# A change to a kernel

A Trainium2 kernel in raw Bass. Each change is traced through the code before it is run; then its result is given, and at the end why.

## The inputs

From the reference program:

~~~python
D_MODEL = 2048
BATCH = 1
SEQ = 512
DEPTH = 1
CHUNK = 64
D_MIX = D_MODEL
ATTN_WIDTH = D_MIX // 2
SSD_WIDTH = D_MIX - ATTN_WIDTH
ATTN_HEAD_DIM = 128
ATTN_Q_HEADS = ATTN_WIDTH // ATTN_HEAD_DIM
ATTN_KV_HEADS = 2
ROPE_THETA = 500000.0
ROPE_PARTIAL_DIV = 4
IDX_HEADS = 16
IDX_HEAD_DIM = 64
IDX_TOPK_MAX = 256
Q_BLOCK = 128
SSD_HEAD_DIM = 64
SSD_HEADS = SSD_WIDTH // SSD_HEAD_DIM
SSD_GROUPS = 4
SSD_HEADS_PER_GROUP = SSD_HEADS // SSD_GROUPS
SSD_STATE = 128
SSD_CONV = 4
SSD_CHUNK = CHUNK
SSD_XBC_WIDTH = SSD_WIDTH + 2 * SSD_GROUPS * SSD_STATE
DEEPNORM_ALPHA = (2.0 * DEPTH) ** 0.25
DEEPNORM_BETA = (8.0 * DEPTH) ** -0.25
LN_EPS = 1e-5
RMS_EPS = 1e-5
IN_WIDTHS = (
    ATTN_Q_HEADS * ATTN_HEAD_DIM,
    ATTN_KV_HEADS * ATTN_HEAD_DIM,
    ATTN_KV_HEADS * ATTN_HEAD_DIM,
    ATTN_WIDTH,
    IDX_HEADS * IDX_HEAD_DIM,
    IDX_HEAD_DIM,
    IDX_HEADS,
    SSD_WIDTH,
    SSD_XBC_WIDTH,
    SSD_HEADS,
)
IN_TOTAL = sum(IN_WIDTHS)
VALUE_COL = 2
def setup_inputs(seed=0):
    out = dict(first_inputs(seed))
    for name, value in second_inputs(seed + 1).items():
        if name != "x":
            out[name + "_2"] = value
    return out
def setup_inputs(seed=0):
    import zlib
    import numpy as np
    out = dict(_drawn_inputs(seed))
    spreads = {}
    factors = {'conv_b': 7.585,
     'ln_b': 3.834,
     'norm1_g_2': 5.291,
     'gm_norm_g_2': 8.0,
     'gm_bs_2': 4.269,
     'q_norm_g_2': 8.0,
     'k_norm_g_2': 8.0,
     'out_norm_g_2': 6.091,
     'norm2_g_2': 4.954,
     'b_group_2': 8.0,
     'b_route_2': 8.0}
    for name, (base, spread) in spreads.items():
        noise = np.random.default_rng([zlib.crc32(name.encode()), seed]).standard_normal(out[name].shape)
        drawn = base * np.exp(spread * noise) if base else spread * noise
        out[name] = __import__('jax').numpy.asarray(drawn.astype(out[name].dtype))
    for name, factor in factors.items():
        out[name] = (out[name] * factor).astype(out[name].dtype)
    return out
~~~

## The kernel

This version passes the check below. Parts that the changes do not touch are left out, as marked.

~~~python
import concourse.bass as bass
from concourse import mybir
from contextlib import ExitStack
import numpy as np
F32 = mybir.dt.float32
I32 = mybir.dt.int32
ALU = mybir.AluOpType
ACT = mybir.ActivationFunctionType
AX = mybir.AxisListType
P = 128
S = 512
D = 2048
TT = S // P
KD = D // P
BLK = 64
NE, NG, EPG, DE = 32, 4, 8, 256
NBLK = 48
QH, KVH, DH = 8, 2, 128
IH, ID = 16, 64
TOPK = 128
SG, SR, SP_ = 4, 4, 64
ALPHA = 2.0 ** 0.25
NEG = -1e30
OUT_OF_REACH = -3.3e38
TAKEN = -3.4e38
C_Q, C_K, C_ZA, C_QI, C_KI, C_Z, C_XBC, C_DT = 0, 1024, 1536, 2560, 3584, 3664, 4688, 6736
# ... lines 27 to 30 left out
    def rope(rot, theta=500000.0):
        half = rot // 2
        inv = np.float32(theta) ** (-np.arange(half, dtype=np.float32) * np.float32(2.0) / np.float32(rot))
        ang = (tok[:, :, None] * inv.astype(np.float32)[None, None, :]).astype(np.float32)
        c, s = np.cos(ang.astype(np.float64)), np.sin(ang.astype(np.float64))
        return (np.concatenate([c, c], -1).reshape(P, -1), np.concatenate([s, -s], -1).reshape(P, -1))
# ... lines 37 to 54 left out
    at, cols, out = 0, {}, []
    for name, a in parts.items():
        a = np.ascontiguousarray(a).astype(np.float32)
        cols[name] = (at, at + a.shape[1])
# ... lines 59 to 61 left out
CONST, COLS = host_constants()
class Steps:
    def __init__(self, eng, own):
        self.eng, self.own, self.n, self.last, self.counts = eng, own, 0, None, {}
    def do(self, ins, sem=None, value=None):
        if sem is None:
            self.n += 1
            ins.then_inc(self.own, 1)
            self.last = (self.own, self.n)
        else:
            if value is None:
                value = self.counts[sem.name] = self.counts.get(sem.name, 0) + 1
            ins.then_inc(sem, 1)
            self.last = (sem, value)
    def settle(self):
        self.eng.wait_ge(*self.last)
def program(nc, a, out):
    ctx = ExitStack()
    with ctx:
        def sb(name, shape, dt=F32):
            return ctx.enter_context(nc.sbuf_tensor(name, shape, dt))
        sems = {}
        def sem(name):
            if name not in sems:
                sems[name] = ctx.enter_context(nc.semaphore(name))
            return sems[name]
        RX = sb("RX", [P, 8192])
        RH = sb("RH", [P, 8192])
        RM = sb("RM", [P, 8192])
        RW = sb("RW", [P, 8192])
        RA = sb("RA", [P, 10240])
        RG = sb("RG", [P, 6144])
        cst = sb("cst", [P, CONST.shape[1]])
        C = {k: cst[:, i:j] for k, (i, j) in COLS.items()}
        ident = C["ident"]
        ps = [ctx.enter_context(nc.psum_tensor(f"bank{i}", [P, 512], F32)) for i in range(8)]
        X = RX[:, :].rearrange("p (k t) -> p k t", k=KD)
        H = RH[:, :].rearrange("p (t d) -> p t d", t=TT)
        Hx = RH[:, :].rearrange("p (t q k) -> p t k q", t=TT, k=KD)
        M = RM[:, :].rearrange("p (k t) -> p k t", k=KD)
        W = RW[:, :].rearrange("p (s k n) -> p s k n", s=4, k=4)
        macc = RG[:, 0:2048]
        mring = RG[:, 2048:6144].rearrange("p (s n) -> p s n", s=2)
        xs = RH[:, 0:4096].rearrange("p (t e) -> p t e", t=TT)
        bfm = RH[:, 4096:6144].rearrange("p (g t) -> p g t", g=SG)
        cfm = RH[:, 6144:8192].rearrange("p (g t) -> p g t", g=SG)
        btm = RA[:, 0:2048].rearrange("p (t e) -> p t e", t=TT)
        SL = RA[:, 2048:4096].rearrange("p (s t) -> p s t", s=4)
        CV = RA[:, 4096:5120].rearrange("p (s t) -> p s t", s=2)
        xdt = RA[:, 2048:4096].rearrange("p (s e) -> p s e", s=2)
        xdd = RA[:, 4096:6144].rearrange("p (s e) -> p s e", s=2)
        Hst = RA[:, 6144:7168]
        Dm = RA[:, 7168:8192].rearrange("p (s r l) -> p s r l", s=2, r=SR)
        Mt = RA[:, 8192:9216].rearrange("p (s r l) -> p s r l", s=2, r=SR)
        GT = RA[:, 9216:9472].rearrange("p (s l) -> p s l", s=2)
        t1 = RA[:, 9472:9728]
        t2 = RA[:, 9728:9984]
        Z = RM[:, 0:4096].rearrange("p (t e) -> p t e", t=TT)
        qT = RH[:, 0:4096].rearrange("p (h t) -> p h t", h=QH)
        qiT = RH[:, 4096:8192].rearrange("p (h t) -> p h t", h=QH)
        kT = RA[:, 0:1024].rearrange("p (h t) -> p h t", h=KVH)
        kiT = sb("kiT", [P, S])[:, :]
        V = RA[:, 1536:2560].rearrange("p (t e) -> p t e", t=TT)
        SC = RA[:, 2560:3072]
        BIAS = RA[:, 3072:3584]
        R = RA[:, 3584:4608].rearrange("p (s n) -> p s n", s=2)
        Pb = RA[:, 4608:6656].rearrange("p (h n) -> p h n", h=4)
        T = RA[:, 4608:6656].rearrange("p (t n) -> p t n", t=TT)
        PT = RA[:, 6656:8704].rearrange("p (k n) -> p k n", k=4)
        RT = RA[:, 6656:7680].rearrange("p (s n) -> p s n", s=2)
        TK = RA[:, 8704:9216].rearrange("p (t n) -> p t n", t=TT)
# ... lines 133 to 135 left out
        XN = RM[:, :].rearrange("p (t d) -> p t d", t=TT)
        XNx = RM[:, :].rearrange("p (t q k) -> p t k q", t=TT, k=KD)
        VA = RA[:, 0:2048].rearrange("p (t e) -> p t e", t=TT)
        UA = RA[:, 2048:4096].rearrange("p (t e) -> p t e", t=TT)
        T2 = RA[:, 4096:6144].rearrange("p (t e) -> p t e", t=TT)
        V2 = RA[:, 6144:8192].rearrange("p (t e) -> p t e", t=TT)
        SQ = RA[:, 8192:10240].rearrange("p (t e) -> p t e", t=TT)
        qT2 = RM[:, 0:2048].rearrange("p (h t) -> p h t", h=4)
        kT2 = RM[:, 2048:4096].rearrange("p (h t) -> p h t", h=4)
        Y = RM[:, 4096:8192].rearrange("p (t e) -> p t e", t=TT)
        yT = RX[:, 0:4096].rearrange("p (k t) -> p k t", k=8)
        off = [0, 512, 896, 1152]
        TRI = 1280
        SPall, ATall, EAall = ([RX[:, b + TRI * w:b + TRI * (w + 1)] for w in range(2)] for b in (0, 2 * TRI, 4 * TRI))
        def tri(part, j):
            return part[:, off[j]:off[j] + S - P * j]
        YSQ = RX[:, 4096:8192].rearrange("p (t e) -> p t e", t=TT)
# ... lines 153 to 165 left out
        SM = sb("SM", [P, TT, 96])
        dtb = sb("dtb", [P, 16])
        alog = sb("alog", [P, 16])
        dsk = sb("dsk", [P, 16])
        convw = sb("convw", [P, 64])
        packrow = sb("packrow", [108, P])
        pack = sb("pack", [P, 108])
        dtx = RA[:, 9984:10048].rearrange("p (t h) -> p t h", t=TT)
        dmx = RA[:, 10048:10112].rearrange("p (t h) -> p t h", t=TT)
        dna = RA[:, 10112:10176].rearrange("p (t h) -> p t h", t=TT)
        dt_ = sb("dt_", [P, TT, 16])
        dtA = sb("dtA", [P, TT, 16])
        ea = alog
        acum = sb("acum", [P, TT, 16])
        tot = sb("tot", [P, TT, 16])
        dec = sb("dec", [P, TT, 16])
        eac = sb("eac", [P, TT, 16])
        cdec = sb("cdec", [P, TT, 16])
        ss = sb("ss", [P, 32])
        rs = sb("rs", [P, 32])
        wi = sb("wi", [P, TT, 16])
# ... lines 187 to 193 left out
        MV = sb("MV", [P, 6, KD])
# ... lines 195 to 203 left out
        WS = RG[:, 2560:3072].rearrange("p (g t) -> p g t", g=4)
        WR = RG[:, 3072:3648].rearrange("p (k e) -> p k e", k=KD)
        br = sb("br", [P, 36])
        L = RA[:, 6144:6288].rearrange("p (t e) -> p t e", t=TT)
# ... lines 208 to 222 left out
        EM = RA[:, 6768:6896].rearrange("p (t e) -> p t e", t=TT)
# ... lines 224 to 233 left out
        IDX = [sb(f"IDX{u}", [BLK, 1], I32) for u in range(2)]
        gates_d = nc.dram_tensor("gates_d", (2, D), F32, kind="Internal").ap()
        xn2_d = nc.dram_tensor("xn2_d", (S, D), F32, kind="Internal").ap()
        slot_d = nc.dram_tensor("slot_d", ((NBLK + 2) * BLK, 1), I32, kind="Internal").ap()
        ys_d = nc.dram_tensor("ys_d", (NBLK * BLK, D), F32, kind="Internal").ap()
# ... lines 239 to 261 left out
        def plan(key, b):
            use[key] = (b, times[b])
            times[b] += 1
        aux = [0]
        def plan_aux(key):
            plan(key, 4 + aux[0] % 4)
            aux[0] += 1
        def posts(c):
            kind = chunks[c][0]
            i = c - first[kind]
            if kind == "xbc":
                return [("T", c, j) for j in range(4)] if i < 3 else []
            if kind == "small":
                return [("T", c, 0)]
            if kind in ("q", "qi", "q2", "k2"):
                return [("T", c, j) for j in range(4)]
            if kind == "kv":
                return [("T", c, j) for j in range(2)]
            return []
        MODSUM = {3 * (v + 1): v for v in range(6)}
        STAGES = [list(range(0, 7)), list(range(7, 14)), list(range(14, 18)), list(range(18, 23)), list(range(23, 27))]
        SBJ = [(h, j) for h in range(4) for j in range(4)]
# ... lines 284 to 338 left out
        def filled(eng, key):
            b, n = use[key]
            eng.wait_ge(bank_full[b], n + 1)
            return ps[b]
        def freed(key):
            b, n = use[key]
            return bank_free[b], n + 1
        phase = {k: sem("phase_" + k) for k in ("pe", "act", "dve", "pool", "sp")}
        phases = {k: 0 for k in phase}
        def barrier(eng, me, who=("pe", "act", "dve")):
            eng.sem_inc(phase[me], 1)
            phases[me] += 1
            for o in who:
                if o != me:
                    eng.wait_ge(phase[o], phases[me])
        small_landed = sem("small_landed")
        x_landed = sem("x_landed")
# ... lines 356 to 361 left out
        SMALL = []
        N_SMALL = 17
        PH_MOE = 10
        block = ctx.enter_context(nc.Block())
        def bcast_row(row):
            return row.partition_broadcast(P)
        @block.sync
        def _(sp):
# ... lines 370 to 390 left out
            for c, q in loads:
# ... lines 392 to 404 left out
                if n == 4:
                    for dst, src in SMALL[1:]:
                        sp.dma_start(dst, src).then_inc(small_landed, 16)
            sp.wait_ge(sem("routed"), 1)
            for me in ("pe", "act", "dve"):
                sp.wait_ge(phase[me], PH_MOE)
            blocks = sp.value_load(nbi[0:1, 0:1], min_val=1, max_val=NBLK)
            wgv = a["w_gate_2"][0].rearrange("e (p k) n -> e p k n", k=KD)
            wuv = a["w_up_2"][0].rearrange("e (p k) n -> e p k n", k=KD)
            wdv = a["w_down_2"][0].rearrange("e (m p) n -> e p m n", p=P)
            with sp.Fori(0, NBLK // 2) as i:
                with sp.If(i * 2 < blocks):
                    for u in range(2):
# ... lines 418 to 422 left out
                        sp.dma_start(WDt[u], wdv[e]).then_inc(sem(f"wd_landed{u}"), 16)
        @block.gpsimd
        def _(pool):
            st = Steps(pool, sem("pool_done"))
            st.do(nc.gpsimd.memset(zidx[:, :], 0))
            st.settle()
            pool.dma_start(slot_d.rearrange("(p n) o -> p (n o)", p=P), zidx[:, :]).then_inc(sem("idx_cleared"), 16)
            wm = a["w_mod_2"].rearrange("(p k) n -> p k n", k=KD)
            for s in range(6 * KD):
                v, kt = divmod(s, KD)
                if s >= 2:
                    pool.wait_ge(mod_used, s - 1)
                if s == 75:
                    for me in ("pe", "act", "dve"):
                        pool.wait_ge(phase[me], 3)
                    st.do(nc.gpsimd.memset(RX[:, 0:D], 0.0))
                    st.settle()
                    spare = ys_d[16 * BLK:, :].rearrange("(n p) d -> p n d", p=P)
                    pool.dma_start(spare, RX[:, 0:D].unsqueeze(1).to_broadcast([P, (NBLK - 16) * BLK // P, D])).then_inc(sem("ys_cleared"), 16)
                pool.dma_start(mring[:, s % 2, :], wm[:, kt, v * D:(v + 1) * D]).then_inc(mod_landed[s % 2], 16)
            pool.wait_ge(sem("routed"), 1)
            pool.wait_ge(sem("idx_cleared"), 16)
            for k in range(2):
                for tt in range(TT):
                    pool.indirect_dma_start(out=slot_d, out_offset=bass.IndirectOffsetOnAxis(ap=sli[:, k, tt:tt + 1], axis=0),
                                            in_=toki[:, tt:tt + 1], in_offset=None).then_inc(sem("idx_stored"), 16)
            pool.wait_ge(sem("idx_stored"), 128)
            pool.wait_ge(sem("xn_stored"), 16)
            for me in ("pe", "act", "dve"):
                pool.wait_ge(phase[me], PH_MOE)
            blocks = pool.value_load(nbi[0:1, 0:1], min_val=1, max_val=NBLK)
            slot_rows = slot_d.rearrange("(b s) o -> b s o", s=BLK)
            def gather(block, w, before):
                pool.wait_ge(sem(f"t_done{w}"), before + 1)
                pool.dma_start(IDX[w][:, :], slot_rows[block]).then_inc(sem(f"id_landed{w}"), 16)
                pool.wait_ge(sem(f"id_landed{w}"), before * 16 + 16)
                pool.sem_inc(sem("pool_passed"), 1)
                pool.indirect_dma_start(out=xg[w], out_offset=None, in_=xn2_d,
                                        in_offset=bass.IndirectOffsetOnAxis(ap=IDX[w][:, 0:1], axis=0)).then_inc(sem(f"xg_landed{w}"), 16)
# ... lines 462 to 466 left out
            for me in ("act", "dve", "pe"):
                pool.wait_ge(phase[me], PH_MOE + 1)
            for tt in range(TT):
                if tt >= 2:
                    pool.wait_ge(sem("picked_used"), tt - 1)
                for k in range(2):
                    pool.indirect_dma_start(out=picked[tt % 2][k], out_offset=None, in_=ys_d,
                                            in_offset=bass.IndirectOffsetOnAxis(ap=sli[:, k, tt:tt + 1], axis=0)).then_inc(sem(f"picked_landed{tt % 2}"), 16)
        @block.tensor
        def _(pe):
            def claim(key):
                b, n = use[key]
                if n:
                    pe.wait_ge(bank_free[b], n)
                return ps[b]
            def full(ins, key):
                ins.then_inc(bank_full[use[key][0]], 1)
                last[0] = (bank_full[use[key][0]], use[key][1] + 1)
            last = [None]
            def bar():
                pe.wait_ge(*last[0])
                barrier(pe, "pe")
            def transposes(key, srcs):
                bk = claim(key)
                for n, src in enumerate(srcs):
                    ins = nc.tensor.transpose(bk[0:src.shape[1], n * P:n * P + src.shape[0]], src, ident[0:src.shape[0], 0:src.shape[0]])
                full(ins, key)
# ... lines 494 to 518 left out
            def mod_sum(v):
                bk = claim(("mod", v))
                pe.wait_ge(mod_ready, v + 1)
                for kt in range(KD):
                    ins = nc.tensor.matmul(bk[:, kt:kt + 1], macc[:, kt:D:KD], C["ones"][:, 0:1], start=True, stop=True)
                full(ins, ("mod", v))
            def post(c):
                kind = chunks[c][0]
                i = c - first[kind]
                for key in posts(c):
# ... lines 529 to 536 left out
                    elif kind in ("q2", "k2"):
                        pe.wait_ge(sem("norm_ready"), 2 if kind == "k2" else 1)
                        transposes(key, [T2[:, tt, j * P:(j + 1) * P] for tt in range(TT)])
                    else:
                        pe.wait_ge(sem("rope_ready"), c - first["q"] + 1)
                        transposes(key, [T[:, tt, j * P:(j + 1) * P] for tt in range(TT)])
            def stage(n):
                for c in STAGES[n]:
                    project(c)
                    if c in MODSUM:
                        mod_sum(MODSUM[c])
                    if c > STAGES[n][0]:
                        post(c - 1)
                post(STAGES[n][-1])
# ... lines 551 to 553 left out
            for kt in range(KD):
                transposes(("xT", kt), [Hx[:, tt, kt, :] for tt in range(TT)])
            pe.wait_ge(small_landed, 16 * N_SMALL)
            transposes("pack", [packrow[0:102, :]])
            pe.wait_ge(xT_dve, 8)
# ... lines 559 to 561 left out
            bk = claim("cum")
            pe.wait_ge(sem("dtA_ready"), 1)
            flat = dtA[:, :, :].rearrange("p t h -> p (t h)")
            nc.tensor.matmul(bk[:, 0:64], C["upto"], flat, start=True, stop=True)
            full(nc.tensor.matmul(bk[:, 64:128], C["ones"], flat, start=True, stop=True), "cum")
            def ssd_front(i):
                c, g = divmod(i, SG)
                bk = claim(("G", i))
                full(nc.tensor.matmul(bk[:, 0:P], bfm[:, g, c * P:(c + 1) * P], cfm[:, g, c * P:(c + 1) * P], start=True, stop=True), ("G", i))
                bk = claim(("AC", i))
                for r in range(SR):
                    ins = nc.tensor.matmul(bk[:, r * P:(r + 1) * P], dtA[:, c, 4 * g + r:4 * g + r + 1].to_broadcast([P, P]), C["upto"],
                                           start=True, stop=True)
                full(ins, ("AC", i))
            def ssd_back(i):
                c, g = divmod(i, SG)
                bk = claim(("Y", i))
                pe.wait_ge(sem("decay_ready"), i + 1)
                for r in range(SR):
                    h = 4 * g + r
                    ins = nc.tensor.matmul(bk[:, r * 64:(r + 1) * 64], Mt[:, i % 2, r, :], xdt[:, c % 2, h * 64:(h + 1) * 64], start=True, stop=True)
                if c:
                    pe.wait_ge(sem("state_ready"), i - 3)
                    ins = nc.tensor.matmul(bk[:, 256:512], cfm[:, g, c * P:(c + 1) * P], Hst[:, g * 256:(g + 1) * 256], start=True, stop=True)
                full(ins, ("Y", i))
                if i < 12:
                    bk = claim(("ST", i))
                    full(nc.tensor.matmul(bk[:, 0:256], btm[:, c, g * P:(g + 1) * P], xdd[:, c % 2, g * 256:(g + 1) * 256], start=True, stop=True), ("ST", i))
            ssd_front(0)
            for i in range(16):
# ... lines 592 to 638 left out
            def scores(h):
                for j in range(4):
                    bk = claim(("Z", h, j))
                    n = S - P * j
                    full(nc.tensor.matmul(bk[:, 0:n], kT2[:, h, j * P:(j + 1) * P], qT2[:, h, j * P:S], start=True, stop=True), ("Z", h, j))
            def log_a(h):
                pe.wait_ge(sem("fail_ready"), h + 1)
                for j in range(4):
                    bk = ps[use["Z", h, j][0]]
                    n = S - P * j
                    for jj in range(j, 4):
                        nc.tensor.matmul(bk[:, (jj - j) * P:n], C["neg_from"] if jj == j else C["neg_ones"], tri(SPall[h % 2], jj),
                                         start=False, stop=False, skip_group_check=True)
                    ins = nc.tensor.matmul(bk[:, 0:P], ident, C["not_before"], start=False, stop=True, skip_group_check=True)
                    ins.then_inc(sem("log_a_ready"), 1)
            def values(h):
                pe.wait_ge(sem("a_ready"), h + 1)
                bk = claim(("O", h))
                for i in range(TT):
                    for j in range(i + 1):
                        ins = nc.tensor.matmul(bk[:, i * P:(i + 1) * P], tri(ATall[h % 2], j)[:, (i - j) * P:(i - j + 1) * P], V2[:, j, h * P:(h + 1) * P],
                                               start=j == 0, stop=j == i)
                full(ins, ("O", h))
# ... lines 662 to 692 left out
                    nc.tensor.matmul(bk[:, tt * NE:(tt + 1) * NE], C["before"] if s == tt else C["ones"], EM[:, s, :], start=s == 0, stop=s == tt)
# ... lines 694 to 699 left out
            for name in ("up_done", "down_done", "t_done"):
                for u in range(2):
                    pe.sem_inc(sem(f"{name}{u}"), 1)
            def turn(block, w, before):
                pe.wait_ge(sem(f"xg_landed{w}"), before * 16 + 16)
                if block is not None:
                    pe.wait_ge(sem("t_taken"), block + 1)
                pe.sem_inc(sem("pe_passed"), 1)
                for kt in range(KD):
                    ins = nc.tensor.transpose(ps[kt // 8][:, (kt % 8) * BLK:(kt % 8 + 1) * BLK], xgx[w][:, kt, :], ident[0:BLK, 0:BLK])
                ins.then_inc(sem(f"t_done{w}"), 1)
# ... lines 711 to 734 left out
        def _(act):
            st = Steps(act, sem("act_done"))
            def fn(dst, src, func, s=None, v=None, **kw):
                st.do(nc.scalar.activation(dst, src, func, **kw), s, v)
            def bar():
                st.settle()
                barrier(act, "act")
            for tt in range(TT):
                act.dma_start(H[:, tt, :], a["x"][0, tt * P:(tt + 1) * P, :]).then_inc(x_landed, 16)
            act.wait_ge(small_landed, 16 * N_SMALL)
            fn(csil[:, :], ccol[:, :], ACT.Silu, sem("csil_ready"))
            for kt in range(1, KD, 2):
# ... lines 747 to 772 left out
            def work(c):
                kind = chunks[c][0]
                i = c - first[kind]
                for j in range(4):
# ... lines 777 to 796 left out
                    elif kind in ("q2", "k2"):
                        bk = filled(act, key)
                        fn(T2[:, j, :], bk[:, :], ACT.Copy)
                        fn(SQ[:, j, :], bk[:, :], ACT.Square, *freed(key))
                    elif kind == "v2":
                        fn(V2[:, j, :], filled(act, key)[:, :], ACT.Copy, *freed(key))
# ... lines 803 to 808 left out
            def stage(n):
                for c in STAGES[n]:
                    if c > STAGES[n][0]:
                        take_post(c - 1)
                    work(c)
                take_post(STAGES[n][-1])
            stage(0)
            bar()
            act.wait_ge(sem("dt_in"), 1)
            fn(dna[:, :, :], dna[:, :, :], ACT.Exp)
            fn(ea[:, :], alog[:, :], ACT.Exp)
            st.settle()
            fn(dna[:, :, :], dna[:, :, :], ACT.Ln, sem("dt_log"), bias=1.0)
            act.wait_ge(sem("cum_ready"), 1)
            fn(eac[:, :, :], acum[:, :, :], ACT.Exp)
            fn(cdec[:, :, :], tot[:, :, :], ACT.Exp)
            fn(dec[:, :, :], dec[:, :, :], ACT.Exp, sem("cum_exp"))
            for i in range(16):
                act.wait_ge(sem("diff_ready"), i + 1)
                fn(Dm[:, i % 2, :, :], Dm[:, i % 2, :, :], ACT.Exp, sem("diff_exp"))
            act.wait_ge(sem("ms_ready"), 1)
            fn(rs[:, 0:16], rs[:, 0:16], ACT.Sqrt, sem("ms_root"))
            for ct in range(8):
                fn(M[:, 8 + ct, :], filled(act, ("ZT", ct))[:, :], ACT.Copy, *freed(("ZT", ct)), scale=pack[:, 80 + ct:81 + ct])
            bar()
            stage(1)
            bar()
            n_relu, n_exp, n_pt = 0, 0, 0
            for i in range(TT):
# ... lines 838 to 845 left out
                for g in range(KVH):
                    for r in range(4):
                        n_exp += 1
                        act.wait_ge(sem("max_ready"), n_exp)
                        fn(Pb[:, r, 0:nk], Pb[:, r, 0:nk], ACT.Exp, sem("exp_done"), bias=nm[:, r:r + 1], accum_out=sm[:, r:r + 1])
                    for kb in range(i + 1):
                        bk = filled(act, ("PT", i, g, kb))
# ... lines 853 to 870 left out
            def norm_hidden(n):
                for tt in range(TT):
                    act.wait_ge(sem("h_rows"), 4 * n + tt + 1)
                    fn(junk, H[:, tt, :], ACT.Square, accum_out=ss[:, tt:tt + 1])
                    st.settle()
                    act.sem_inc(sem("sq_done"), 1)
                act.wait_ge(sem("msq_ready"), n + 1)
                fn(rs[:, 0:4], rs[:, 0:4], ACT.Sqrt, sem("msq_root"))
# ... lines 879 to 885 left out
            def soften(h):
                act.wait_ge(sem("abs_ready"), h + 1)
                fn(EAall[h % 2], EAall[h % 2], ACT.Exp)
                st.settle()
# ... lines 890 to 949 left out
            for me in ("dve", "pe"):
                act.wait_ge(phase[me], PH_MOE + 1)
            act.dma_start(gate, bcast_row(gates_d[1])).then_inc(sem("gate_landed"), 16)
            for tt in range(TT):
# ... lines 954 to 957 left out
        def _(dve):
            v = nc.vector
            st = Steps(dve, sem("dve_done"))
            def bar():
                st.settle()
                barrier(dve, "dve")
            def tt_(dst, x, y, op, s=None, n=None):
                st.do(v.tensor_tensor(dst, x, y, op), s, n)
            def ts(dst, x, s1, s2, op0, op1=None, s=None, n=None):
                if op1 is None:
                    st.do(v.tensor_scalar(dst, x, s1, None, op0), s, n)
                else:
                    st.do(v.tensor_scalar(dst, x, s1, s2, op0, op1), s, n)
            def stt(dst, x, sc, y, op0, op1, s=None, n=None):
                st.do(v.scalar_tensor_tensor(out=dst, in0=x, scalar=sc, in1=y, op0=op0, op1=op1), s, n)
            def per(x, shape):
                return x.unsqueeze(len(x.shape)).to_broadcast(shape)
            mod_step = [0]
# ... lines 976 to 991 left out
            def mod_take(vec):
                key = ("mod", vec)
                bk = filled(dve, key)
                tt_(MV[:, vec, :], bk[:, 0:KD], bmod[:, vec, :], ALU.add, *freed(key))
                st.settle()
                tt_(MV[:, vec, :], MV[:, vec, :], lmod[:, vec, :], ALU.add, sem("mod_out"))
                st.settle()
            def mod_hook(c):
                if c < 18:
                    mod_steps((6, 5, 5)[c % 3])
            dve.wait_ge(sem("const_landed"), 16)
            dve.wait_ge(small_landed, 16 * N_SMALL)
            for kt in range(0, KD, 2):
                st.do(v.tensor_copy(X[:, kt, :], filled(dve, ("xT", kt))[:, :]), *freed(("xT", kt)))
# ... lines 1006 to 1011 left out
            def rotate(view, cos, sin, heads, half):
                for tt in range(TT):
                    x = view[:, tt]
                    n = heads * 2 * half
                    A = RT[:, 0, 0:n].rearrange("p (h d) -> p h d", h=heads)
                    B = RT[:, 1, 0:n].rearrange("p (h d) -> p h d", h=heads)
# ... lines 1018 to 1025 left out
            def inv_mean(dst, src, n, eps, s):
                ts(dst, src, 1.0 / n, eps, ALU.mult, ALU.add)
                st.settle()
                st.do(v.reciprocal(dst, dst), s)
            def work(c):
# ... lines 1031 to 1073 left out
                elif kind in ("va", "q2", "k2"):
# ... lines 1075 to 1085 left out
                    x = buf[:, :, :].rearrange("p t (h d) -> p (t h) d", d=P)
                    tt_(x, x, per(rs[:, 0:16], [P, 16, P]), ALU.mult)
                    st.settle()
                    if kind == "va":
                        tt_(VA, VA, gmg[:, :].unsqueeze(1).to_broadcast([P, TT, 512]), ALU.mult)
                    else:
                        dve.sem_inc(sem("norm_ready"), 1)
                elif kind == "out2":
# ... lines 1094 to 1102 left out
            def stage(n):
                for c in STAGES[n]:
                    if c in MODSUM:
                        mod_take(MODSUM[c])
                    work(c)
                    mod_hook(c)
            stage(0)
            bar()
            tt_(dtx[:, :, :], SM[:, :, 80:96], dtb[:, :].unsqueeze(1).to_broadcast([P, TT, 16]), ALU.add)
            st.settle()
            ts(dmx[:, :, :], dtx[:, :, :], 0.0, None, ALU.max)
            stt(dna[:, :, :], dtx[:, :, :], -1.0, dtx[:, :, :], ALU.mult, ALU.min, s=sem("dt_in"))
            dve.wait_ge(sem("dt_log"), 1)
            tt_(dt_[:, :, :], dna[:, :, :], dmx[:, :, :], ALU.add)
            st.settle()
            stt(dtA[:, :, :], dt_[:, :, :], -1.0, ea[:, :].unsqueeze(1).to_broadcast([P, TT, 16]), ALU.mult, ALU.mult, s=sem("dtA_ready"))
            bk = filled(dve, "cum")
            st.do(v.tensor_copy(acum[:, :, :].rearrange("p t h -> p (t h)"), bk[:, 0:64]))
            st.do(v.tensor_copy(tot[:, :, :].rearrange("p t h -> p (t h)"), bk[:, 64:128]), *freed("cum"))
            st.settle()
            tt_(dec[:, :, :], tot[:, :, :], acum[:, :, :], ALU.subtract, s=sem("cum_ready"))
            dve.wait_ge(sem("cum_exp"), 1)
            def heads(x, n=64):
                return x.rearrange("p (h e) -> p h e", e=n)
            def front(i):
                c, g = divmod(i, SG)
                if g == 0:
                    if c >= 2:
                        filled(dve, ("Y", 4 * (c - 1) - 1))
                        filled(dve, ("ST", 4 * (c - 1) - 1))
                    tt_(heads(xdt[:, c % 2, :]), heads(xs[:, c, :]), per(dt_[:, c, :], [P, 16, 64]), ALU.mult)
                    st.settle()
                    tt_(heads(xdd[:, c % 2, :]), heads(xdt[:, c % 2, :]), per(dec[:, c, :], [P, 16, 64]), ALU.mult)
                tt_(GT[:, i % 2, :], filled(dve, ("G", i))[:, 0:P], C["upto"], ALU.mult, *freed(("G", i)))
                bk = filled(dve, ("AC", i))
                for r in range(SR):
                    h = 4 * g + r
                    ts(Dm[:, i % 2, r, :], bk[:, r * P:(r + 1) * P], acum[:, c, h:h + 1], 0.0, ALU.subtract, ALU.min,
                       **(dict(zip(("s", "n"), freed(("AC", i)))) if r == SR - 1 else {}))
                st.settle()
                dve.sem_inc(sem("diff_ready"), 1)
            def middle(i):
                dve.wait_ge(sem("diff_exp"), i + 1)
                tt_(Mt[:, i % 2], Dm[:, i % 2], GT[:, i % 2, :].unsqueeze(1).to_broadcast([P, SR, P]), ALU.mult, s=sem("decay_ready"))
            def back(i):
                c, g = divmod(i, SG)
                cols = slice(g * 256, (g + 1) * 256)
                bk = filled(dve, ("Y", i))
                tt_(heads(t2), heads(xs[:, c, cols]), per(dsk[:, 4 * g:4 * g + 4], [P, 4, 64]), ALU.mult)
                st.settle()
                if c:
                    tt_(heads(t1), heads(bk[:, 256:512]), per(eac[:, c, 4 * g:4 * g + 4], [P, 4, 64]), ALU.mult)
                    st.settle()
                    tt_(t2, t2, t1, ALU.add)
                    st.settle()
                tt_(t1, bk[:, 0:256], t2, ALU.add, *freed(("Y", i)))
                st.settle()
                z = Z[:, c, cols]
                tt_(z, z, t1, ALU.mult)
                st.settle()
                st.do(v.tensor_tensor_reduce(out=t1, in0=z, in1=z, scale=1.0, scalar=0.0, op0=ALU.mult, op1=ALU.add,
                                             accum_out=ss[:, i:i + 1]))
                if i < 12:
                    hs = Hst[:, cols]
                    bs = filled(dve, ("ST", i))
                    if c == 0:
                        st.do(v.tensor_copy(hs, bs[:, 0:256]), *freed(("ST", i)))
                    else:
                        tt_(heads(hs), heads(hs), per(cdec[:, c, 4 * g:4 * g + 4], [P, 4, 64]), ALU.mult)
                        st.settle()
                        tt_(hs, hs, bs[:, 0:256], ALU.add, *freed(("ST", i)))
                    st.settle()
                    dve.sem_inc(sem("state_ready"), 1)
            front(0)
            for i in range(16):
                if i < 15:
                    front(i + 1)
                middle(i)
                if i:
                    back(i - 1)
            back(15)
            st.settle()
            inv_mean(rs[:, 0:16], ss[:, 0:16], 256, 1e-5, sem("ms_ready"))
            dve.wait_ge(sem("ms_root"), 1)
            for i in range(16):
                c, g = divmod(i, SG)
                z = Z[:, c, g * 256:(g + 1) * 256]
                ts(z, z, rs[:, i:i + 1], None, ALU.mult, s=sem("gated_ready"))
            bar()
            stage(1)
# ... lines 1193 to 1195 left out
            for i in range(TT):
                nk = (i + 1) * P
                diag = slice(i * P, nk)
                if i == 0:
                    ts(BIAS[:, 0:P], C["late_chunk"], NEG, None, ALU.mult)
                else:
                    sc = SC[:, 0:nk]
                    for hd in range(IH):
# ... lines 1204 to 1265 left out
            def norm_hidden(n):
                dve.wait_ge(sem("sq_done"), 4 * n + 4)
                inv_mean(rs[:, 0:4], ss[:, 0:4], D, 1e-6, sem("msq_ready"))
                dve.wait_ge(sem("msq_root"), n + 1)
                for tt in range(TT):
                    ts(XN[:, tt, :], H[:, tt, :], rs[:, tt:tt + 1], None, ALU.mult, s=sem("xn_ready"))
# ... lines 1272 to 1288 left out
            def negative_abs(h):
                if h >= 2:
                    dve.wait_ge(sem("log_a_ready"), 4 * (h - 1))
                for j in range(4):
                    z = filled(dve, ("Z", h, j))[:, 0:S - P * j]
                    ts(tri(SPall[h % 2], j), z, 0.0, None, ALU.max)
                st.settle()
                for j in range(4):
                    z = ps[use["Z", h, j][0]][:, 0:S - P * j]
                    stt(tri(EAall[h % 2], j), tri(SPall[h % 2], j), -2.0, z, ALU.mult, ALU.add)
                st.settle()
                dve.sem_inc(sem("abs_ready"), 1)
            def softplus(h):
                dve.wait_ge(sem("log_ready"), h + 1)
                tt_(SPall[h % 2], SPall[h % 2], EAall[h % 2], ALU.add)
                st.settle()
                for j in range(4):
                    part = tri(SPall[h % 2], j)[:, 0:P]
                    tt_(part, part, C["before"], ALU.mult)
                st.settle()
                dve.sem_inc(sem("fail_ready"), 1)
            def take_values(h):
                key = ("O", h)
                bk = filled(dve, key)
                st.do(v.tensor_copy(Y[:, :, 512 + h * P:512 + (h + 1) * P], bk[:, :].rearrange("p (t d) -> p t d", t=TT)), *freed(key))
# ... lines 1314 to 1352 left out
            def first_of(onehot, scratch_max, width):
                rank = C["rank4" if width == 4 else "rank8"].unsqueeze(1).to_broadcast([P, TT, width])
                st.settle()
                tt_(onehot, onehot, rank, ALU.mult)
                st.settle()
                st.do(v.tensor_reduce(scratch_max, onehot, AX.X, ALU.max))
                st.settle()
                tt_(onehot, onehot, per(scratch_max, [P, TT, width]), ALU.is_equal)
                st.settle()
# ... lines 1362 to 1430 left out
            for name in ("t_taken", "h_ready", "y_taken_dve"):
                dve.sem_inc(sem(name), 1)
            def take_turned(block, w, before):
                dve.wait_ge(sem(f"t_done{w}"), before + 2)
                dve.wait_ge(sem(f"up_done{w}"), before + 1)
                for n in range(2):
                    half = slice(8 * n, 8 * n + 8)
                    ins = v.tensor_tensor(xmul[:, half, :], ps[n][:, :].rearrange("p (k s) -> p k s", s=BLK),
                                          per(G2[:, half], [P, 8, BLK]), ALU.mult)
                ins.then_inc(sem("t_taken"), 1)
                dve.wait_ge(sem("t_taken"), block + 2)
                v.tensor_tensor(xgT[w], xmul, per(MV[:, 3, :], [P, KD, BLK]), ALU.add).then_inc(sem("xt_ready"), 1)
            take_turned(0, 0, 0)
            with dve.Fori(0, NBLK // 2) as i:
# ... lines 1445 to 1468 left out
_INS = ["x", "w_in", "w_out", "conv_w", "conv_b", "dt_bias", "a_log", "d_skip", "ssd_norm_w", "ln_g", "ln_b", "c_2",
# ... lines 1470 to 1472 left out
def kernel(**inputs):
# ... lines 1474 to 1477 left out
    for name in _INS:
        arr = np.ascontiguousarray(inputs[name])
        arrays[f"in_{name}"] = arr
        args[name] = nc.dram_tensor(f"in_{name}", arr.shape, mybir.dt.from_np(arr.dtype), kind="ExternalInput").ap()
    arrays["in_const"] = CONST
    args["const"] = nc.dram_tensor("in_const", CONST.shape, F32, kind="ExternalInput").ap()
    out = nc.dram_tensor("out_0", (1, S, D), F32, kind="ExternalOutput").ap()
# ... lines 1485 to 1488 left out
~~~

## The check

Each version is built for the chip and then run in the instruction-level simulator with its race detector on. The run must end, and the outputs must be finite and agree with the reference within bounds. A version can fail by a data race, a semaphore race, a deadlock, NaN or inf, wrong values, a read of memory that it has not written, or a refusal by the build. The simulator fills memory that was never written with NaN and refuses most reads of bytes that still belong to an earlier tile.

## Change 1, to the kernel above

~~~diff
--- before.py
+++ after.py
@@ -113,9 +113,9 @@
         Hst = RA[:, 6144:7168]
         Dm = RA[:, 7168:8192].rearrange("p (s r l) -> p s r l", s=2, r=SR)
         Mt = RA[:, 8192:9216].rearrange("p (s r l) -> p s r l", s=2, r=SR)
-        GT = RA[:, 9216:9472].rearrange("p (s l) -> p s l", s=2)
+        neg_ident = RA[:, 9216:9344]
         t1 = RA[:, 9472:9728]
-        t2 = RA[:, 9728:9984]
+        sqj = RA[:, 9728:9984]
         Z = RM[:, 0:4096].rearrange("p (t e) -> p t e", t=TT)
         qT = RH[:, 0:4096].rearrange("p (h t) -> p h t", h=QH)
         qiT = RH[:, 4096:8192].rearrange("p (h t) -> p h t", h=QH)
@@ -176,7 +176,7 @@
         dt_ = sb("dt_", [P, TT, 16])
         dtA = sb("dtA", [P, TT, 16])
         ea = alog
-        acum = sb("acum", [P, TT, 16])
+        nacum = sb("nacum", [P, TT, 16])
         tot = sb("tot", [P, TT, 16])
         dec = sb("dec", [P, TT, 16])
         eac = sb("eac", [P, TT, 16])
@@ -432,6 +432,25 @@
                 v, kt = divmod(s, KD)
                 if s >= 2:
                     pool.wait_ge(mod_used, s - 1)
+                if s == 40:
+                    for me in ("pe", "act", "dve"):
+                        pool.wait_ge(phase[me], 1)
+                    pool.wait_ge(small_landed, 16 * N_SMALL)
+                    pool.wait_ge(sem("dtA_ready"), 1)
+                    pool.wait_ge(sem("cum_exp"), 1)
+                    for c in range(TT):
+                        def heads(x):
+                            return x.rearrange("p (h e) -> p h e", e=64)
+                        def per_head(x):
+                            return x.unsqueeze(2).to_broadcast([P, 16, 64])
+                        if c >= 2:
+                            filled(pool, ("Y", 4 * (c - 1) - 1))
+                            filled(pool, ("ST", 4 * (c - 1) - 1))
+                        st.do(nc.gpsimd.tensor_tensor(heads(xdt[:, c % 2, :]), heads(xs[:, c, :]), per_head(dt_[:, c, :]), ALU.mult))
+                        st.settle()
+                        st.do(nc.gpsimd.tensor_tensor(heads(xdd[:, c % 2, :]), heads(xdt[:, c % 2, :]), per_head(dec[:, c, :]), ALU.mult),
+                              sem("xd_ready"))
+                        st.do(nc.gpsimd.tensor_tensor(heads(xs[:, c, :]), heads(xs[:, c, :]), per_head(dsk[:, :]), ALU.mult), sem("skip_ready"))
                 if s == 75:
                     for me in ("pe", "act", "dve"):
                         pool.wait_ge(phase[me], 3)
@@ -570,13 +589,15 @@
                 full(nc.tensor.matmul(bk[:, 0:P], bfm[:, g, c * P:(c + 1) * P], cfm[:, g, c * P:(c + 1) * P], start=True, stop=True), ("G", i))
                 bk = claim(("AC", i))
                 for r in range(SR):
-                    ins = nc.tensor.matmul(bk[:, r * P:(r + 1) * P], dtA[:, c, 4 * g + r:4 * g + r + 1].to_broadcast([P, P]), C["upto"],
-                                           start=True, stop=True)
-                full(ins, ("AC", i))
+                    nc.tensor.matmul(bk[:, r * P:(r + 1) * P], dtA[:, c, 4 * g + r:4 * g + r + 1].to_broadcast([P, P]), C["upto"],
+                                     start=True, stop=True)
+                full(nc.tensor.matmul(bk[:, :], C["before"], neg_ident.unsqueeze(1).to_broadcast([P, SR, P]),
+                                      start=False, stop=True, skip_group_check=True), ("AC", i))
             def ssd_back(i):
                 c, g = divmod(i, SG)
                 bk = claim(("Y", i))
                 pe.wait_ge(sem("decay_ready"), i + 1)
+                pe.wait_ge(sem("xd_ready"), c + 1)
                 for r in range(SR):
                     h = 4 * g + r
                     ins = nc.tensor.matmul(bk[:, r * 64:(r + 1) * 64], Mt[:, i % 2, r, :], xdt[:, c % 2, h * 64:(h + 1) * 64], start=True, stop=True)
@@ -820,12 +841,32 @@
             st.settle()
             fn(dna[:, :, :], dna[:, :, :], ACT.Ln, sem("dt_log"), bias=1.0)
             act.wait_ge(sem("cum_ready"), 1)
-            fn(eac[:, :, :], acum[:, :, :], ACT.Exp)
+            fn(eac[:, :, :], nacum[:, :, :], ACT.Exp, scale=-1.0)
             fn(cdec[:, :, :], tot[:, :, :], ACT.Exp)
             fn(dec[:, :, :], dec[:, :, :], ACT.Exp, sem("cum_exp"))
+            def decays(i):
+                c, g = divmod(i, SG)
+                bk = filled(act, ("AC", i))
+                if i >= 2:
+                    act.wait_ge(sem("decay_ready"), i - 1)
+                for r in range(SR):
+                    h = 4 * g + r
+                    fn(Dm[:, i % 2, r, :], bk[:, r * P:(r + 1) * P], ACT.Exp, *(freed(("AC", i)) if r == SR - 1 else (None, None)),
+                       bias=nacum[:, c, h:h + 1])
+                st.settle()
+                act.sem_inc(sem("diff_exp"), 1)
+            def squares(i):
+                c, g = divmod(i, SG)
+                act.wait_ge(sem("gate_done"), i + 1)
+                fn(sqj, Z[:, c, g * 256:(g + 1) * 256], ACT.Square, accum_out=ss[:, i:i + 1])
+                st.settle()
+                act.sem_inc(sem("ms_summed"), 1)
             for i in range(16):
-                act.wait_ge(sem("diff_ready"), i + 1)
-                fn(Dm[:, i % 2, :, :], Dm[:, i % 2, :, :], ACT.Exp, sem("diff_exp"))
+                decays(i)
+                if i >= 2:
+                    squares(i - 2)
+            squares(14)
+            squares(15)
             act.wait_ge(sem("ms_ready"), 1)
             fn(rs[:, 0:16], rs[:, 0:16], ACT.Sqrt, sem("ms_root"))
             for ct in range(8):
@@ -1108,6 +1149,7 @@
                     mod_hook(c)
             stage(0)
             bar()
+            ts(neg_ident, ident, NEG, None, ALU.mult)
             tt_(dtx[:, :, :], SM[:, :, 80:96], dtb[:, :].unsqueeze(1).to_broadcast([P, TT, 16]), ALU.add)
             st.settle()
             ts(dmx[:, :, :], dtx[:, :, :], 0.0, None, ALU.max)
@@ -1117,51 +1159,35 @@
             st.settle()
             stt(dtA[:, :, :], dt_[:, :, :], -1.0, ea[:, :].unsqueeze(1).to_broadcast([P, TT, 16]), ALU.mult, ALU.mult, s=sem("dtA_ready"))
             bk = filled(dve, "cum")
-            st.do(v.tensor_copy(acum[:, :, :].rearrange("p t h -> p (t h)"), bk[:, 0:64]))
+            ts(nacum[:, :, :].rearrange("p t h -> p (t h)"), bk[:, 0:64], -1.0, None, ALU.mult)
             st.do(v.tensor_copy(tot[:, :, :].rearrange("p t h -> p (t h)"), bk[:, 64:128]), *freed("cum"))
             st.settle()
-            tt_(dec[:, :, :], tot[:, :, :], acum[:, :, :], ALU.subtract, s=sem("cum_ready"))
+            tt_(dec[:, :, :], tot[:, :, :], nacum[:, :, :], ALU.add, s=sem("cum_ready"))
             dve.wait_ge(sem("cum_exp"), 1)
             def heads(x, n=64):
                 return x.rearrange("p (h e) -> p h e", e=n)
-            def front(i):
-                c, g = divmod(i, SG)
-                if g == 0:
-                    if c >= 2:
-                        filled(dve, ("Y", 4 * (c - 1) - 1))
-                        filled(dve, ("ST", 4 * (c - 1) - 1))
-                    tt_(heads(xdt[:, c % 2, :]), heads(xs[:, c, :]), per(dt_[:, c, :], [P, 16, 64]), ALU.mult)
-                    st.settle()
-                    tt_(heads(xdd[:, c % 2, :]), heads(xdt[:, c % 2, :]), per(dec[:, c, :], [P, 16, 64]), ALU.mult)
-                tt_(GT[:, i % 2, :], filled(dve, ("G", i))[:, 0:P], C["upto"], ALU.mult, *freed(("G", i)))
-                bk = filled(dve, ("AC", i))
-                for r in range(SR):
-                    h = 4 * g + r
-                    ts(Dm[:, i % 2, r, :], bk[:, r * P:(r + 1) * P], acum[:, c, h:h + 1], 0.0, ALU.subtract, ALU.min,
-                       **(dict(zip(("s", "n"), freed(("AC", i)))) if r == SR - 1 else {}))
-                st.settle()
-                dve.sem_inc(sem("diff_ready"), 1)
             def middle(i):
                 dve.wait_ge(sem("diff_exp"), i + 1)
-                tt_(Mt[:, i % 2], Dm[:, i % 2], GT[:, i % 2, :].unsqueeze(1).to_broadcast([P, SR, P]), ALU.mult, s=sem("decay_ready"))
+                bk = filled(dve, ("G", i))
+                st.do(v.tensor_tensor(Mt[:, i % 2], Dm[:, i % 2], bk[:, 0:P].unsqueeze(1).to_broadcast([P, SR, P]), ALU.mult), *freed(("G", i)))
+                st.settle()
+                dve.sem_inc(sem("decay_ready"), 1)
             def back(i):
                 c, g = divmod(i, SG)
                 cols = slice(g * 256, (g + 1) * 256)
                 bk = filled(dve, ("Y", i))
-                tt_(heads(t2), heads(xs[:, c, cols]), per(dsk[:, 4 * g:4 * g + 4], [P, 4, 64]), ALU.mult)
-                st.settle()
+                dve.wait_ge(sem("skip_ready"), c + 1)
+                skip = xs[:, c, cols]
                 if c:
                     tt_(heads(t1), heads(bk[:, 256:512]), per(eac[:, c, 4 * g:4 * g + 4], [P, 4, 64]), ALU.mult)
+                    tt_(skip, bk[:, 0:256], skip, ALU.add)
                     st.settle()
-                    tt_(t2, t2, t1, ALU.add)
-                    st.settle()
-                tt_(t1, bk[:, 0:256], t2, ALU.add, *freed(("Y", i)))
+                    st.do(v.tensor_tensor(t1, skip, t1, ALU.add), *freed(("Y", i)))
+                else:
+                    tt_(t1, bk[:, 0:256], skip, ALU.add, *freed(("Y", i)))
                 st.settle()
                 z = Z[:, c, cols]
-                tt_(z, z, t1, ALU.mult)
-                st.settle()
-                st.do(v.tensor_tensor_reduce(out=t1, in0=z, in1=z, scale=1.0, scalar=0.0, op0=ALU.mult, op1=ALU.add,
-                                             accum_out=ss[:, i:i + 1]))
+                tt_(z, z, t1, ALU.mult, sem("gate_done"))
                 if i < 12:
                     hs = Hst[:, cols]
                     bs = filled(dve, ("ST", i))
@@ -1173,15 +1199,12 @@
                         tt_(hs, hs, bs[:, 0:256], ALU.add, *freed(("ST", i)))
                     st.settle()
                     dve.sem_inc(sem("state_ready"), 1)
-            front(0)
             for i in range(16):
-                if i < 15:
-                    front(i + 1)
                 middle(i)
                 if i:
                     back(i - 1)
             back(15)
-            st.settle()
+            dve.wait_ge(sem("ms_summed"), 16)
             inv_mean(rs[:, 0:16], ss[:, 0:16], 256, 1e-5, sem("ms_ready"))
             dve.wait_ge(sem("ms_root"), 1)
             for i in range(16):
~~~

### Trace

1. Hunks in diff order.
- Views in RA: `GT` (9216:9472) goes and `neg_ident` (9216:9344) arrives; `t2` becomes `sqj` on the same columns.
- `acum` becomes `nacum`, same size.
- Pool: at `s == 40` a block waits on phase, `small_landed`, `dtA_ready` and `cum_exp`, then writes `xdt`, `xdd` and `xs`, incrementing `xd_ready` and `skip_ready`.
- PE: each AC bank gets a fifth matmul with `start=False`; `ssd_back` waits on `xd_ready`.
- ACT: `eac` is read from `nacum` with scale -1; `decays` reads AC banks and writes `Dm`; `squares` writes `sqj` and `ss`, with `gate_done` and `ms_summed`.
- DVE: writes `neg_ident`; `front` is removed; `middle` reads G from PSUM; `back` uses `skip`; the final settle becomes a wait on `ms_summed`.

2. `neg_ident`: are the bytes written before PE reads them? `ts(neg_ident, ident, NEG, None, ALU.mult)` precedes several `st.settle()` calls on the same counter, and `dtA_ready` is incremented after them. PE waits `dtA_ready` before "cum" and so before `ssd_front(0)`. The view's 128 columns do not meet `Mt` (ends 9216) or `t1` (starts 9472). Closed by that wait.

3. `nacum`: DVE writes it from `bk[:, 0:64]`, settles, then increments `cum_ready` on `dec`. ACT waits `cum_ready` before `eac` and before every `decays`. The signs hold: tot + (-acum) is the former difference, and scale -1 restores acum. Left-out lines might still use the old name; none printed does.

4. Pool block, its position in the ring loop. The wait above it is `if s >= 2: pool.wait_ge(mod_used, s - 1)`. At s = 2 it wants 1, so slot 0's first load must be consumed: one increment per consumed load. At s = 39 it wants 38; at s = 40 it wants 39, before the new block is entered. How many increments exist when stage 0 ends?
The hook is `if c < 18: mod_steps((6, 5, 5)[c % 3])`, and stage 0 is c = 0 to 6: 6, 5, 5, 6, 5, 5, 6, total 38. The body of `mod_steps` is left out, so the count is checked otherwise. Over c = 0 to 17 the total is 6 × 16 = 96 = 6 * KD, exactly the number of loads. `MODSUM` has v = 0 at c = 3, when 16 loads are consumed, and v = 1 at c = 6, when 32 are. The arguments therefore count loads.

5. Does anything supply a thirty-ninth consumption before SSD ends? The next printed hook is c = 7, the first chunk of `stage(1)`. DVE runs `stage(0)`, `bar()`, the SSD code, `bar()`, then `stage(1)`. No printed SSD line of DVE calls `mod_steps`. The old passing block at s = 75 gives a comparison: it wants 74, and stages 0 and 1 supply 75, so that block sits within reach. At s = 40 the need is 39 against 38. Loads 38 and 39 are issued into the two slots, and Pool then stands before its new block.

6. What needs Pool meanwhile? PE `ssd_back(0)` has `pe.wait_ge(sem("xd_ready"), c + 1)`, wanting 1; only Pool's `xdd` instruction increments it. DVE runs `middle(0)`, `middle(1)`, then `back(0)`, where `filled(dve, ("Y", 0))` waits for the PE matmul. It would then also wait on `skip_ready` for 1, again Pool's. DVE cannot reach c = 7, so `mod_used` stays at 38. The ring is Pool on `mod_used` 39, DVE on bank Y, PE on `xd_ready`, and Pool again. Nothing printed breaks it.

7. Rest of the Pool block, were it entered. `heads(xdt)` and the rest are SBUF operands, legal for GpSimd; `tensor_tensor` reads no PSUM. `xdd` reads `xdt` after `st.settle()`. `xs` is scaled in place after `xdt` has read it. The reuse waits on Y and ST of chunk c-1's predecessor are restated with `filled(pool, ...)`: at c = 2 these are Y 3 and ST 3. Those close on their own terms.

8. AC accumulation. Four matmuls with `start=True` write columns 0:128, 128:256, 256:384 and 384:512 of one bank, then one with `start=False` covers all 512. The Trainium skill's PSUM page states that a `first_mm` matmul clears the written bits of the whole 2 KiB bank in the quadrants it writes. After r = 3 only columns 384:512 hold their bits, so the mask matmul adds there and overwrites 0:384. For r = 0, 1, 2 the bank holds 0 or NEG without acum[l], and `Dm` becomes exp(-acum[m]) in the kept triangle. That is wrong, and may overflow where the decay over 128 tokens is large. `skip_group_check=True` does not alter the bits. This is a second fault.

9. Mask orientation: the product is NEG × before[l, m]. `softplus` multiplies [key, query] by `C["before"]`, keeping key before query, so m > l is masked, the complement of `upto`. The direction holds; step 8's fault is in the bits alone.

10. ACT: `decays(i)` waits `decay_ready` i - 1 for i ≥ 2, so at i = 2 `Dm` slot 0 is free after `middle(0)`. `squares(0)` runs after `decays(2)`, which among DVE's loop steps needs only `middle(0)`. `decays(15)` needs `middle(13)`, which DVE reaches after `back(12)`; no cycle arises from these. `ss` is complete at `ms_summed` 16, which replaces the removed settle.

11. DVE neighbours: `t1` and `skip` are settled before their sum; `Y` is freed on the later read, after the settle of the earlier one. `gate_done` precedes the ACT square, and `z` is rescaled only after `ms_root`. `middle` takes one PSUM tensor input, which the engine allows.

12. Weighing: the wrong mask would spoil `Dm` from i = 0, but results come only if the run ends. The ring of step 6 stands on every schedule, at the first `ssd_back`, before any Y bank is filled. The forecast is a hang, with Pool one load short of its block.

Verdict before the run: it deadlocks (chance of passing: 4 in 100).

### Result

The version produced NaN or inf.

~~~text
NonfiniteError: dt.float32@bank2_set:[[512, 128], [1, 128]]_acted has 105 nonfinite elements, 0.640869140625%
~~~

## Trying a fix

Step 8 found it. In `bank2_set` of [512, 128], 105 = 14 + 13 + ... + 1 elements are the kept columns of partitions 114 to 127 in one head's slice, where exp(-acum[m]) overflows. Step 6's ring, Pool wanting 39 of 38 consumptions, is patched too.

~~~diff
--- before.py
+++ after.py
@@ -433,5 +433,5 @@
                 if s >= 2:
                     pool.wait_ge(mod_used, s - 1)
-                if s == 40:
+                if s == 39:
                     for me in ("pe", "act", "dve"):
                         pool.wait_ge(phase[me], 1)
@@ -589,9 +589,10 @@
                 full(nc.tensor.matmul(bk[:, 0:P], bfm[:, g, c * P:(c + 1) * P], cfm[:, g, c * P:(c + 1) * P], start=True, stop=True), ("G", i))
                 bk = claim(("AC", i))
+                nc.tensor.matmul(bk[:, :], C["before"], neg_ident.unsqueeze(1).to_broadcast([P, SR, P]),
+                                 start=True, stop=False, skip_group_check=True)
                 for r in range(SR):
-                    nc.tensor.matmul(bk[:, r * P:(r + 1) * P], dtA[:, c, 4 * g + r:4 * g + r + 1].to_broadcast([P, P]), C["upto"],
-                                     start=True, stop=True)
-                full(nc.tensor.matmul(bk[:, :], C["before"], neg_ident.unsqueeze(1).to_broadcast([P, SR, P]),
-                                      start=False, stop=True, skip_group_check=True), ("AC", i))
+                    ins = nc.tensor.matmul(bk[:, r * P:(r + 1) * P], dtA[:, c, 4 * g + r:4 * g + r + 1].to_broadcast([P, P]), C["upto"],
+                                           start=False, stop=True, skip_group_check=True)
+                full(ins, ("AC", i))
             def ssd_back(i):
                 c, g = divmod(i, SG)
~~~

The mask matmul now clears the bank and sets the bits of all 512 columns, so each head's sum is added: kept exponents stay near or below zero and masked ones near -1e30. At s = 39 Pool needs 38 consumptions, exactly what stage 0 supplies, so `xd_ready` can come. The remaining risks are the left-out bank plan and order of `ssd_front` and `ssd_back`, and races around the Pool block that the early stop hid. Chance of passing: 84 in 100.

The patched version failed with a data race.

~~~text
RaceCondition: Single-core race (core 0)
WRITE(RA) without proper synchronization with prior op READ(RA) which is DVE instruction #232, but this WRITE is only synchronized with DVE instructions through #231.
Prior Instruction I-6124 : DVE TensorTensor wait:S[bank_free4]>=16 out=[dt.float32@RM_set+3584:[[8192, 128], [1, 256]]] in=[dt.float32@RM_set+3584:[[8192, 128], [1, 256]], dt.float32@RA_set+9472:[[10240, 128], [1, 256]]] op=AluOpType.mult  update:S[gate_done]++1
Current Instruction I-6127 : DVE TensorTensor wait:S[skip_ready]>=4 out=[dt.float32@RA_set+9472:[[10240, 128], [1, 256]]] in=[dt.float32@bank5_set+256:[[512, 128], [1, 256]], dt.float32@eac_set+60:[[64, 128], [1, 4], [0, 64]]] op=AluOpType.mult  update:S[dve_done]++1
~~~

### A second try, on top of the first

The first try's overflow and ring are gone: the prior instruction belongs to `back(14)`, past every `xd_ready` wait, so a race they hid now shows. `RM_set+3584` is `Z[:, 3, 512:768]`, and `RA_set+9472` is `t1`, which its multiply into `gate_done` reads. The current write of `t1`, with `eac_set+60` and `skip_ready` 4, belongs to `back(15)`. For i below 12 the state update settles; 12 and 13 are followed by `middle`, which settles; 14 is followed by neither. The wait on `bank_free4` precedes the multiply, hence synchronisation only through #231. Change 1 removed the settle after the multiply together with the reduction. The repair needs completion of `t1`'s read before its reuse; a settle beside the multiply gives it for every i, on DVE's own count.

~~~diff
--- before.py
+++ after.py
@@ -1190,4 +1190,5 @@
                 z = Z[:, c, cols]
                 tt_(z, z, t1, ALU.mult, sem("gate_done"))
+                st.settle()
                 if i < 12:
                     hs = Hst[:, cols]
~~~

The settle waits for `gate_done` at i + 1, raised only by the multiply just issued, so it cannot deadlock, and `t1` is free before `back(15)` writes it. The last multiply is also settled before `rs` is used on `Z`. What remains is whether later code, first reached after this race, holds another fault: the barrier orders Pool's last reads of `xs` and `xdt`, and the ring resumes with stage 1. Chance of passing: 88 in 100.

The patched version passed the check.

The pass confirms that the three hunks together end cleanly; not run on a chip. The settle cures the `t1` reuse, but for i below 12 it also makes the state update wait for the gate product, which it does not read; a settle before `back` writes `t1` would order less. The hang at 40 is unproven, and the new position leaves no spare count: it needs 38 of 38. Both counts rest on `mod_steps`, whose body is left out. The first try misread the first message's pattern: `[[512, 128], [1, 128]]` is 128 partitions with a row step of 512, and 128 columns in each, so 105 of 16384 elements. The count fits the kept triangle, but the message does not name the elements.

## Why change 1 failed

The rule is on the Trainium skill's PSUM page: `first_mm` clears written bits over a whole bank in the quadrants it writes, here all four, and a later matmul without it adds only where a bit is set. Before the change nothing accumulated in the AC bank, and DVE's `ALU.min` with 0.0 capped the exponent. A chip would give wrong numbers with no error of its own.

For `t1`, the checker wants a read to be known complete before the same engine overwrites the bytes; queue order does not count. The settle between the gate product and the reduction supplied that before.

For Pool, work that another engine waits for may not stand behind a count which that engine raises only afterwards; before the change no printed SSD step waited for Pool.

The trace in hindsight. Step 8 found the cause of the first message, even the overflow. Step 12 went wrong: "results come only if the run ends". The check lists NaN or inf as a failure of its own, and the message names a PSUM bank read by ACT, not an output. The ring does not close first: `ssd_back(0)` waits for `decay_ready`, and so for `decays(0)`, before it waits for `xd_ready`, and DVE reaches `back(0)` only after `middle(1)`, which needs `decays(1)`. ACT's first `Exp` on the AC bank therefore runs without `xd_ready`.

The shortage of steps 4 to 6 recounts correctly, 38 against 39. It is likely a real later hang, but none of these runs shows it.

Step 11 passed over `t1` between `back(14)` and `back(15)`; the second run objected to it, and the patched version settles the gate product. It also misdescribes how `Y` is freed where `c` is not 0: both reads of the bank come before the settle, and the sum that frees it reads only `skip` and `t1`, so the free is still safe. Step 10 misplaces `middle(13)`: the loop runs `middle(i)` before `back(i - 1)`, so DVE reaches it after `back(11)`, not `back(12)`. That slip does not change its finding of no cycle.

To carry over. When a `start=False` matmul is added over a PSUM bank, replay the written bits through every earlier `start=True` in that bank. When two faults are found, compare which instruction comes first, since a non-finite value can stop the check where it is computed, as it did here at ACT's `Exp`. When a settle is removed, look at the last iterations too, where a conditional block or a neighbouring call no longer supplies one.
